# A change to a kernel

A Trainium2 kernel in raw Bass. Each change is traced through the code before it is run; then its result is given, and at the end why.

## The inputs

From the reference program:

~~~python
D_MODEL = 1024
BATCH = 1
SEQ = 2048
DEPTH = 1
DEC_BATCH = 8
DEC_SEQ = 4
PAST_LEN = 2048
PAGE_SIZE = 128
W_GROUP = D_MODEL // 4
D_MIX = 4 * W_GROUP
N_HEADS = 4
HEAD_DIM = W_GROUP // N_HEADS
N_IN_COLS = 9 * W_GROUP
CONV_A = 4
CONV_B = 3
RGLRU_C = 8.0
POOL_WINDOWS = (2, 4, 8, 16)
POOL_BUF = max(POOL_WINDOWS) - 1
POOL_GROUP = W_GROUP // len(POOL_WINDOWS)
D_FF = 4 * D_MODEL
Q_BLOCK = 128
SB_BIAS_INIT = -7.0
ALPHA = (2.0 * DEPTH) ** 0.25
BETA = (8.0 * DEPTH) ** -0.25
LN_EPS = 1e-5
kernel_name = "hybrid_parallel_heads_decode_step"
~~~

The reference program's inputs, by name, type and shape:

~~~text
x_prompt: float32 [1, 2048, 1024]
x_sample: float32 [8, 4, 1024]
cache_k: float32 [1, 160, 128, 4, 64]
cache_v: float32 [1, 160, 128, 4, 64]
state_rglru_h: float32 [1, 8, 256]
state_conv_a: float32 [1, 8, 3, 256]
state_conv_b: float32 [1, 8, 2, 256]
state_pool: float32 [1, 8, 15, 256]
page_table: int32 [8, 16]
ln_in_g: float32 [1024]
ln_in_b: float32 [1024]
w_in: float32 [1, 1024, 2304]
conv_a_w: float32 [1, 4, 256]
conv_a_b: float32 [1, 256]
lru_wa: float32 [1, 4, 64, 64]
lru_ba: float32 [1, 256]
lru_wx: float32 [1, 4, 64, 64]
lru_bx: float32 [1, 256]
lru_lambda: float32 [1, 256]
conv_b_w: float32 [1, 3, 256]
sb_bias: float32 [1, 4]
pool_w: float32 [1, 4, 64, 64]
pool_scale: float32 [1, 256]
w_out: float32 [1, 1024, 1024]
ln1_g: float32 [1, 1024]
ln1_b: float32 [1, 1024]
w_ff1: float32 [1, 1024, 4096]
w_ff2: float32 [1, 4096, 1024]
ln2_g: float32 [1, 1024]
ln2_b: float32 [1, 1024]
~~~

## The kernel

This version passes the check below. Parts that the changes do not touch are left out, as marked.

~~~python
from contextlib import ExitStack, contextmanager
import numpy as np
import concourse.bass as bass
from concourse import mybir
F32 = mybir.dt.float32
F32R = mybir.dt.float32r
I32 = mybir.dt.int32
ACT = mybir.ActivationFunctionType
ALU = mybir.AluOpType
P = 128
D = 1024
KT = D // P
SEQ = 2048
DECB, DECT = 8, 4
SMP = DECB * DECT
TOK = SEQ + SMP
BLK = 416
NB = TOK // BLK
ROW = 104
NR = BLK // ROW
NC_IN = 18
# ... lines 22 to 35 left out
HD = 64
NH = 4
PAGE = 128
NPG = 16
PAST = NPG * PAGE
RING = 4
# ... lines 42 to 44 left out
CHW = 512
# ... lines 46 to 50 left out
X_AT = 0
W_AT = (0, 64, 192)
EPS = 1e-5
# ... lines 54 to 56 left out
XA, GA, XB, GB, GC, Q, K, V, XP = range(9)
ORDER = [(g, c) for g in (XA, GA, XB, GC, GB, XP, K, V, Q) for c in (0, 1)]
AT = {gc: n for n, gc in enumerate(ORDER)}
# ... lines 60 to 63 left out
NATB = NR * NB
XFB = NB * KT // 2
# ... lines 66 to 78 left out
def base_of(b):
    return PRE + STEPS_B * b
# ... lines 81 to 94 left out
def tile_at(n):
    kind, b, q, i = step_at(n)
# ... lines 97 to 103 stand in the diff
    p = 2 * i + q % 2
    if q < 2:
# ... lines 106 to 112 stand in the diff
N_SETS, N_UNITS = len(SETS), 4 * len(SETS)
FIRST = [SETS.index((c, h, c)) for c in range(CH) for h in range(NH)]
FINAL = [SETS.index((c, h, 0)) for c in range(CH) for h in range(NH)]
ALONE = 20
SLOTS = N_UNITS + 4
SHARE = (50, 50, SLOTS - ALONE - 100)
SLOT_AT = {}
for _b, _n in enumerate(SHARE):
# ... lines 121 to 146 stand in the diff
B_IN = [16 * (3 * (n + 1) + (n + 1) // NB) for n in range(2 * NB)]
# ... lines 148 to 151 left out
def p_slot(p):
    return p if p < GRP else SLOT_OF.get(p, p % 2)
def last_p_step(p):
    return P_AT[p, NB - 1] if (p, NB - 1) in P_AT else P_AT[p, NB - 2]
# ... lines 156 to 164 stand in the diff
def v_tiles_done(tau):
    return len(V_AT_STEP) + len([t for t in V_AT_SLOT if t < tau])
TOPS = [t for t in range(N_UNITS) if SETS[t // 4][0] == SETS[t // 4][2]]
# ... lines 168 to 175 left out
def build(nc, x_all, w_all, pvec, lnp, rows2, gates_a, gates_x, poolw, sbh, sbr, masks, ident_d, ck, cv, ptab,
          st_h, st_a, st_b, st_p, y_out, kv_out, so_out):
    ctx = ExitStack()
    with ctx:
        def sb(name, shape, dt=F32, stack=ctx):
            return stack.enter_context(nc.sbuf_tensor(name, shape, dt))
        def sb_at(name, shape, dt, mod, stack=ctx):
            short = (mod - (nc.sbuf_base + 31) // 32 * 32) % LINES
            if short:
                sb(f"before_{name}", [P, short // 4], F32, stack)
            return sb(name, shape, dt, stack)
        def sem(name):
            return ctx.enter_context(nc.semaphore(name))
        proj_d = nc.dram_tensor("proj_scratch", (NC_IN, P, TOK), F32, kind="Internal").ap()
# ... lines 190 to 192 left out
        PS = ctx.enter_context(nc.psum_tensor("PS", [P, 8, 512], F32))
        ident = sb("ident", [P, P])
# ... lines 195 to 197 left out
        ln_gb = sb("ln_gb", [P, 4, KT])
# ... lines 199 to 202 left out
        bn = sb("bn", [P, 4, 2, 6])
        mv = sb("mv", [P, 4, 2])
        var = sb("var", [P, 4])
        std = sb("std", [P, 4])
        rstd = sb("rstd", [P, 4])
        nmr = sb("nmr", [P, 4])
# ... lines 209 to 214 left out
            stage = sb("stage", [P, STG, BLK], F32, e1)
# ... lines 216 to 261 left out
        with ExitStack() as e:
            ah = sb_at("a_hi", [P, KT, BLK], F32R, X_AT, e)
            al = sb("a_lo", [P, KT, BLK], F32R, e)
            xr = sb("x_residual", [P, KT, BLK], F32, e)
            acc = sb("mlp_sum", [P, KT, BLK], F32, e)
            hh = sb("h_hi", [P, KT, BLK], F32R, e)
            hl = sb("h_lo", [P, KT, BLK], F32R, e)
            hf = sb("h_full", [P, 2, BLK], F32, e)
# ... lines 270 to 283 stand in the diff
                kqs = sb("qkv_sample", [P, 6, SMP], F32, e4)
                knw = sb("k_new_hi_lo", [P, 2, 2, SMP], F32R, e4)
                vnw = sb("v_new_hi_lo", [SMP, 2, 2 * P], F32R, e4)
# ... lines 287 to 306 left out
                nat3 = sb("nat3", [P, NR, D], F32, e3)
# ... lines 308 to 319 left out
        def w_hi(n):
# ... lines 321 to 326 stand in the diff
            return raw[:, n % 2, :].rearrange("p (k h c) -> p h k c", h=2, c=P)
# ... lines 328 to 334 left out
        s_ve, s_std, s_nmr = sem("var_made"), sem("std_made"), sem("nmr_made")
        s_nat, s_natv = sem("tile_normalised"), sem("tile_normalised_by_vector")
        s_root = sem("root_tried")
        s_xr0 = [sem(f"first_rows_in{n}") for n in range(NR)]
        s_bt = sem("back_transposed")
        s_xh, s_xl = sem("x_hi_made"), sem("x_lo_made")
        s_pst, s_ev1 = sem("proj_step_done"), sem("proj_evacuated")
# ... lines 342 to 366 left out
        s_qin, s_qhi, s_qlo = sem("q_in"), sem("q_hi_made"), sem("q_lo_made")
        s_kin2, s_khi, s_klo = sem("k_in"), sem("k_hi_made"), sem("k_lo_made")
        s_vin2, s_vtr, s_vhi, s_vlo = sem("v_in"), sem("v_transposed"), sem("v_hi_made"), sem("v_lo_made")
        s_vts, s_vin3 = sem("v_tile_stored"), sem("v_tile_in")
        s_z, s_sn, s_car, s_scan2, s_w = sem("z_done"), sem("sn_made"), sem("carry_set"), sem("scan_made"), sem("w_made")
# ... lines 372 to 376 left out
        s_yh, s_yl = sem("y_hi_made"), sem("y_lo_made")
        s_step, s_oev, s_ft = sem("step_done"), sem("outproj_evacuated"), sem("forward_transposed")
        s_r, s_hf, s_hh, s_hl = sem("relu_made"), sem("h_full_made"), sem("h_hi_made"), sem("h_lo_made")
# ... lines 380 to 390 stand in the diff
        def place_free(eng, other, b, k):
# ... lines 392 to 395 left out
            if b == NB - 1 and i >= 2:
                eng.wait_ge(s_t1st[i - 2], 16 * NB)
                eng.wait_ge(other, b * KT + k - 3)
# ... lines 399 to 404 stand in the diff
        def page_loads(eng, u):
            m = u % 32
            src = ck if u < 32 else cv
# ... lines 408 to 418 left out
            def up(self, ins):
                ins.then_inc(self.sem, 1)
                self.n += 1
            def sync(self):
                wait_apart(self.eng, self.sem, self.base + self.n)
            def op(self, ins):
                self.up(ins)
                self.sync()
# ... lines 427 to 436 left out
        def _(sp):
# ... lines 438 to 504 left out
            def stored(g, half, c):
                if c < 2:
                    for d in range(c * CHW // BLK, (c * CHW + CHW - 1) // BLK + 1):
                        j = P_AT[P_OF[g, half], d]
                        sp.wait_ge(s_stg[j % STG], 16 * (j // STG + 1))
# ... lines 510 to 515 stand in the diff
                for half in range(2):
                    sp.dma_start(qst[HD * half:HD * half + HD, :], rows).then_inc(s_qin, 16)
# ... lines 518 to 523 stand in the diff
                for half in range(2):
                    sp.dma_start(kst[HD * half:HD * half + HD, :], rows).then_inc(s_kin2, 16)
            def load_v_rows(m):
                a, pair = divmod(m, 2)
                stored(V, pair, a)
# ... lines 529 to 535 stand in the diff
                sp.wait_ge(s_vlo, m + 1)
# ... lines 537 to 562 left out
            def load_x1(b):
                if b:
                    sp.wait_ge(s_fev, (b - 1) * FT + KT)
# ... lines 566 to 572 stand in the diff
                    sp.wait_ge(s_glo, SUNITS)
# ... lines 574 to 584 left out
            def sample_inputs():
                sp.wait_ge(s_yc_st, 16 * CH * NH)
                sp.wait_ge(s_pt, 16)
                for c in range(2):
                    for n, src in enumerate((proj_d[AT[Q, c]], kv_out[c], kv_out[2 + c])):
                        sp.dma_start(kqs[:, 2 * n + c, :], src[:, SEQ:TOK]).then_inc(s_kqs, 16)
            def sample_pages(u):
                if u == 0:
# ... lines 593 to 599 stand in the diff
                    for tau in p_taus(j, half):
# ... lines 601 to 625 left out
            for n in range(N_STEPS):
                b, r = divmod(n - PRE, STEPS_B)
                if b == 3:
                    if r == 9:
                        for u in range(0, RING, 2):
                            sample_pages(u)
# ... lines 632 to 641 stand in the diff
                    attention(SLOT_AT[n])
                if n < PRE:
# ... lines 644 to 667 left out
        def _(pe):
# ... lines 669 to 722 left out
            def scores(t):
                v, i, w, top = unit(t)
                if i == 0:
                    pe.wait_ge(s_klo, v + 1)
                    if v in FIRST:
                        pe.wait_ge(s_qlo, FIRST.index(v) + 1)
# ... lines 729 to 737 stand in the diff
# ... lines 738 to 874 left out
            def dense(n, groups=range(KT)):
# ... lines 876 to 886 left out
                out = PS[:, (N_P + n) % 3, 0:BLK]
                for g in groups:
# ... lines 889 to 901 stand in the diff
                        elif kind == "up" and q == 0:
                            pe.wait_ge(s_xl, (NB + b) * KT + k + 1)
# ... lines 904 to 913 left out
            def last_tiles(half):
                for m in range(3):
# ... lines 916 to 923 left out
# ... lines 924 to 930 stand in the diff
# ... lines 931 to 937 left out
            def first_half(src):
                for j in range(NR):
# ... lines 940 to 964 stand in the diff
                pe.matmul(out, lmean[:, :], lhl[:, 0, :], start=True, stop=False)
                pe.matmul(out, lmean[:, :], lhl[:, 1, :], start=False, stop=True).then_inc(s_stat, 1)
# ... lines 967 to 973 left out
            for j in range(NB * GRP, N_P):
                if j - 1 in A_AT:
# ... lines 976 to 982 stand in the diff
                    attention(tau)
# ... lines 984 to 995 stand in the diff
# ... lines 996 to 1012 left out
# ... lines 1013 to 1019 stand in the diff
            def split_hi(p):
                act.wait_ge(s_raw[p % 2], 16 * (p // 2 + 1))
                if p >= 4:
                    act.wait_ge(s_pst, last_p_step(freed_by(p)) + 1)
# ... lines 1024 to 1031 stand in the diff
            def block_norm(b):
                act.wait_ge(s_nmr, b + 1)
                for j in (0, 2):
                    row = x_rows(b)[0:ROW, j, :]
# ... lines 1036 to 1094 left out
            def d_act(n):
                act.wait_ge(s_dgp, n + 1)
                if n:
                    act.wait_ge(s_mst[2], 16 * n)
# ... lines 1099 to 1112 stand in the diff
            def sigmoids(t):
                v, i, w, top = unit(t)
                c, h, a = SETS[v]
                act.wait_ge(s_z, t + 1)
                if t == 0:
                    act.wait_ge(s_pst, P_AT[NC_IN - 1, 1] + 1)
                if t >= 3:
                    act.wait_ge(s_tr, t - 2)
                act.activation(sP[:, t % 3, 0:w], PS[:, 6, 0:w], ACT.Sigmoid, scale=HD ** -0.5, bias=bias_h[:, h:h + 1])
                if t >= 5:
                    act.wait_ge(s_w, t - 4)
                    act.wait_ge(s_car, t)
                act.activation(nP[:, t % 5, 0:w], PS[:, 6, 0:w], ACT.Sigmoid, scale=-HD ** -0.5, bias=nbias_h[:, h:h + 1]).then_inc(s_sn, 1)
# ... lines 1126 to 1131 stand in the diff
                act.activation(wth[:, 0:nj, i * P:(i + 1) * P], PS[:, 5 + 2 * (t % 2), 0:w].rearrange("p (j q) -> p j q", q=P),
                               ACT.Copy).then_inc(s_wth, 1)
            def low_part(w):
                act.wait_ge(s_av, FINAL[w] + 1)
                if w:
# ... lines 1137 to 1145 stand in the diff
                if tau % 4 == 2 and (tau + 2) // 4 < N_SETS:
# ... lines 1147 to 1158 left out
            def hidden(n):
# ... lines 1160 to 1162 left out
# ... lines 1163 to 1169 stand in the diff
                wait_apart(act, s_hf, f + 1)
# ... lines 1171 to 1177 stand in the diff
# ... lines 1178 to 1182 left out
                act.activation(ah[:, k:k + 2, :], yin[:, k:k + 2, :], ACT.Copy).then_inc(s_yh, 1)
            def row_std(e):
# ... lines 1185 to 1230 stand in the diff
                else:
# ... lines 1232 to 1286 left out
            for j in range((NB - 1) * GRP, N_P):
                if j == NB * GRP:
                    act.wait_ge(s_const, CONST_ALL)
                    act.wait_ge(s_lam, 1)
                    own.up(act.activation(lam[:, :, 1], lam[:, :, 0], ACT.Exp, scale=-1.0))
# ... lines 1292 to 1298 stand in the diff
                    if half and j in V_AT_STEP:
                        round_v(V_AT_STEP[j])
# ... lines 1301 to 1313 left out
            for n in range(N_STEPS + 1):
# ... lines 1315 to 1324 left out
                    hi_ahead(n + 2)
# ... lines 1326 to 1365 stand in the diff
            own = Tally(dve, s_dve)
            def split_lo(p):
                dve.wait_ge(s_wh, p + 1)
                dve.tensor_tensor(halves(wp_lo(p)), raw_halves(p), halves(wp_hi(p)).bitcast(F32), ALU.subtract).then_inc(s_wl, 1)
# ... lines 1370 to 1427 left out
            def op(ins):
                own.up(ins)
                own.sync()
# ... lines 1431 to 1529 left out
            def d_mix(n):
# ... lines 1531 to 1564 left out
                if b == 0:
# ... lines 1566 to 1569 left out
                    op(dve.tensor_tensor(d5[:, 0:16], d5[:, 0:16], x[:, BUFP:BUFP + 16], ALU.subtract))
# ... lines 1571 to 1580 stand in the diff
                                  vmk[:, :, :, 0:HD].bitcast(F32), ALU.subtract).then_inc(s_vlo, 1)
# ... lines 1582 to 1623 left out
            def result(n):
# ... lines 1625 to 1627 left out
                if kind == "out":
                    if o == 0:
                        dve.wait_ge(s_x1in, 16 * (b + 1))
                    dve.scalar_tensor_tensor(out=xr[:, o, :], in0=xr[:, o, :], scalar=ALPHA, in1=ps, op0=ALU.mult,
# ... lines 1632 to 1640 stand in the diff
                    dve.tensor_tensor(acc[:, o, :], acc[:, o, :], ps, ALU.add).then_inc(s_fev, 1)
# ... lines 1642 to 1650 left out
            def row_var(e):
# ... lines 1652 to 1658 left out
                dve.tensor_scalar(var[0:ROW, j:j + 1], mv[0:ROW, j, 1:2], EPS, None, ALU.add).then_inc(s_ve, 1)
            def row_rstd(e):
# ... lines 1661 to 1698 stand in the diff
                    own.up(dve.bn_stats(bn[0:ROW, j, 1, :], PS[0:ROW, 4 + j, :]))
# ... lines 1700 to 1704 left out
                for j in js:
                    for half in range(2):
                        row = nat3[0:ROW, j, half * 512:half * 512 + 512]
                        src = PS[0:ROW, 4 + j, :] if half else row
# ... lines 1709 to 1723 left out
            def norm1_stream(b, o):
                dve.wait_ge(s_oev, b * KT + o + 1)
                if o == 0:
                    own.up(dve.memset(lmean[:, :].bitcast(F32), 1.0 / D))
                    return
                so_far = xr[:, 0, :] if o == 1 else lsum[:, :]
                dve.scalar_tensor_tensor(out=ldev[:, :], in0=so_far, scalar=-1.0 / o, in1=xr[:, o, :], op0=ALU.mult,
                                         op1=ALU.add).then_inc(s_del, 1)
                ins = dve.tensor_tensor(lsum[:, :], so_far, xr[:, o, :], ALU.add)
                if o < KT - 1:
                    op(ins)
# ... lines 1735 to 1741 stand in the diff
                        op(ins)
# ... lines 1743 to 1753 stand in the diff
                for k in ks:
# ... lines 1755 to 1764 stand in the diff
                    dve.scalar_tensor_tensor(out=xr[:, k, :], in0=xr[:, k, :], scalar=ln_gb[:, 2, k:k + 1], in1=lrs[:, :],
                                             op0=ALU.mult, op1=ALU.mult).then_inc(s_lny, 1)
            def norm1_x_lo(b, ks):
                for k in ks:
# ... lines 1769 to 1785 stand in the diff
                row = nat3[0:ROW, j, :]
# ... lines 1787 to 1882 left out
            for j in range(NB * GRP + 1, N_P):
# ... lines 1884 to 1891 left out
                if j == FIN_AT:
                    own.sync()
# ... lines 1894 to 1900 stand in the diff
                    if half and j in V_AT_STEP:
                        round_v(V_AT_STEP[j])
                    for tau in p_taus(j, half):
                        if tau:
                            scan(tau - 1)
# ... lines 1906 to 1911 stand in the diff
                tau = SLOT_AT.get(n, -1)
                b, r = divmod(n - PRE, STEPS_B)
                if 0 <= b < NB - 1 and r == 56:
# ... lines 1915 to 1970 stand in the diff
                token_half(0, m)
# ... lines 1972 to 2133 left out
~~~

## The check

Each version is built for the chip and then run in the instruction-level simulator with its race detector on. The run must end, and the outputs must be finite and agree with the reference within bounds. A version can fail by a data race, a semaphore race, a deadlock, NaN or inf, wrong values, a read of memory that it has not written, or a refusal by the build. The simulator fills memory that was never written with NaN and refuses most reads of bytes that still belong to an earlier tile.

## Change 1, to the kernel above

~~~diff
--- before.py
+++ after.py
@@ -97,7 +97,7 @@
     if kind == "out":
         return NC_IN + i
     if kind == "late":
-        return AT[V, i]
+        return AT[LATES[i]]
     if kind == "up":
         f = KT * q + i
         return f + (26 if f < 8 else 26 if f < 16 else 42)
@@ -106,7 +106,9 @@
         return 42 + p
     return p + (74 if p < 4 else 82)
 STEPS_B = FT + FT + KT
-PRE = KT + 2
+LATES = [(g, c) for g in (K, Q, V) for c in (0, 1)]
+LATE = len(LATES)
+PRE = KT + LATE
 N_STEPS = PRE + NB * STEPS_B - KT
 CH = SEQ // CHW
 SETS = [(c, h, a) for c in range(CH) for h in range(NH) for a in range(c, -1, -1)]
@@ -121,26 +123,29 @@
     for _j in range(_n):
         SLOT_AT[base_of(_b) + 8 + _j] = ALONE + sum(SHARE[:_b]) + _j
 ROWS2 = (1, 2, 4, 6)
-STAT_AT = {base_of(b) + r: (b + 1, which) for b in range(NB - 1) for which, r in enumerate((65, 67))}
+def norm1_from(b):
+    return base_of(b - 1) + 64 if b else KT
+NORM1_AT = {norm1_from(b) + d: (b, d) for b in range(NB) for d in range(1 - KT, 6)}
 KORD = (0, 1, 2, 3, 6, 7, 4, 5)
 NEED = (4, 8, 12, 16, 16)
 GRP = 4
 FIN = NC_IN - GRP
 P_STEPS = [(p, b) for b in range(NB) for p in range(GRP)]
-P_STEPS += [(p, b) for p in range(GRP, FIN) for b in range(NB)]
-P_STEPS += [(p, b) for b in range(NB) for p in range(FIN, NC_IN) if b < NB - 1 or p < NC_IN - 2]
+P_STEPS += [(p, b) for p in range(GRP, FIN - 2) for b in range(NB)]
+P_STEPS += [(p, b) for p in range(FIN - 2, FIN) for b in range(NB - 1)]
+P_STEPS += [(p, b) for b in (1, 0, 2, 3) for p in range(FIN, NC_IN)]
 N_P = len(P_STEPS)
 P_AT = {pb: j for j, pb in enumerate(P_STEPS)}
 FIN_AT = P_AT[FIN, 0]
 STG = 4
 STORES = [16 * len(range(u, N_P, STG)) for u in range(STG)]
 PORD = [(XA, 0), (GA, 0), (XA, 1), (GA, 1), (XB, 0), (GC, 0), (GB, 0), (XP, 0), (XB, 1), (GC, 1), (GB, 1), (XP, 1)] + [
-    (g, c) for g in (K, Q, V) for c in (0, 1)]
+    (K, 0), (K, 1), (Q, 0), (V, 0), (Q, 1), (V, 1)]
 P_OF = {gc: p for p, gc in enumerate(PORD)}
 A_AT = {21 + 3 * n: n for n in range(2 * NB)}
 B_AT = {j: n for n, j in enumerate((37, 40, 43, 46, 49, 55, 57, 59, 61, 63))}
 D_AT = {j: n for n, j in enumerate((50, 52, 54, 56, 58, 60, 62, 64, 66, 68))}
-SPLIT = {16: 4, 17: 5, 24: 6, 29: 7, 34: 8, 39: 9, 44: 10, 49: 11, 54: 12, 59: 13, 64: 14, 66: 15, 67: 16, 69: 17, 84: 18, 86: 19}
+SPLIT = {16: 4, 17: 5, 24: 6, 29: 7, 34: 8, 39: 9, 44: 10, 49: 11, 54: 12, 59: 13, 63: 14, 65: 15, 66: 16, 67: 17, 82: 18, 83: 19}
 SLOT_OF = {14: 0, 15: 3, 16: 2, 17: 1, 18: 2, 19: 0}
 FREED = {4: 0, 5: 1, 14: 12, 15: 3, 16: 2, 17: 13, 18: 16, 19: 14}
 A_IN = [16 * (2 * (n // 2 + 1) + 2 * len([m for m in range(n % 2, n + 1, 2) if m % NB == NB - 1])) for n in range(2 * NB)]
@@ -156,9 +161,10 @@
 def freed_by(p):
     return FREED.get(p, p - 2)
 def p_taus(j, half):
-    tau = 2 * (j - 78) + 1 + half
-    return [tau] if 0 <= tau < ALONE else []
-V_AT_STEP = {78: 0, 81: 1, 83: 2}
+    tau = 2 * (j - FIN_AT - 7) + 1 + half
+    last = [ALONE - 1] if (j, half) == (N_P - 1, 1) else []
+    return [tau] + last if 0 <= tau else []
+V_AT_STEP = {FIN_AT + 7: 0, FIN_AT + 10: 1, FIN_AT + 12: 2}
 V_AT_SLOT = {24: 3, 40: 4, 60: 5, 80: 6, 110: 7}
 def v_made(h, a):
     return 2 * a + h // 2
@@ -270,14 +276,16 @@
             ptb = sb("ptb", [1, DECB * NPG], I32, e)
             sb("behind_ptb", [P, 2 * BLK - P], F32, e)
             with ExitStack() as e4:
+                wth = sb_at("wT_hi", [P, 4, CHW], F32R, X_AT, e4)
+                wtl = sb("wT_lo", [P, 4, CHW], F32R, e4)
+                vhl = sb("v_hi_lo", [P, 4, P], F32R, e4)
+                qs1 = sb("q_hi_lo_1", [P, CHW], F32R, e4)
+                sb("behind_q_hi_lo_1", [P, CHW], F32, e4)
                 khl = sb("k_hi_lo", [P, 2, 2, CHW], F32R, e4)
                 vmk = sb("v_made", [P, 2, 4, P], F32R, e4)
-                vhl = sb("v_hi_lo", [P, 4, P], F32R, e4)
-                qs = sb("q_hi_lo", [P, 2, CHW], F32R, e4)
+                qs0 = sb("q_hi_lo_0", [P, CHW], F32R, e4)
+                sP = sb("s_prompt", [P, 3, CHW], F32, e4)
                 nP = sb("n_prompt", [P, 5, CHW + 1], F32, e4)
-                sP = sb("s_prompt", [P, 3, CHW], F32, e4)
-                wth = sb_at("wT_hi", [P, 4, CHW], F32R, X_AT, e4)
-                wtl = sb("wT_lo", [P, 4, CHW], F32R, e4)
             with ExitStack() as e4:
                 ghl = sb("pages_hi_lo", [P, 2, 2, 4 * 2 * P], F32R, e4)
                 sS = sb("s_sample", [P, PAST + SMP], F32, e4)
@@ -321,6 +329,8 @@
             return whl[n % 3 - 1] if n % 3 else wc, 0
         def w_lo(n):
             return whl[n % 3 - 1] if n % 3 else wc, 1
+        def q_of(w):
+            return qs1 if w % 2 else qs0
         def halves(w):
             return bass.AP(w[0], w[1] * HALF, [[WT, P], [ODD, 2], [P, KT // 2], [1, P]])
         def raw_halves(n):
@@ -380,11 +390,11 @@
         s_fev = sem("mlp_evacuated")
         s_xfa, s_xfd = sem("x_full_even_made"), sem("x_full_odd_made")
         s_row, s_out, s_so = sem("row_scaled"), sem("y_stored"), sem("state_stored")
-        s_fh, s_fc, s_natd = sem("first_half_transposed"), sem("first_half_copied"), sem("first_half_normalised")
+        s_fh, s_fc = sem("first_half_transposed"), sem("first_half_copied")
         s_row2 = sem("last_half_rows_scaled")
         s_gb = sem("gb_in")
         s_hstep, s_hev = sem("token_half_done"), sem("token_half_summed")
-        s_lev, s_late = sem("late_evacuated"), sem("late_stored")
+        s_lev, s_late = sem("late_evacuated"), [sem(f"late_stored{n}") for n in range(STG)]
         s_sum, s_spr, s_del, s_sq = sem("ln_sum_made"), sem("ln_spread_made"), sem("ln_deviation_made"), sem("ln_deviation_squared")
         s_lhi, s_llo, s_stat = sem("ln_hi_made"), sem("ln_lo_made"), sem("ln_mean_or_variance_done")
         s_lve, s_lsd, s_lny, s_xfin = sem("ln_eps_added"), sem("ln_root_made"), sem("ln_scaled"), sem("x_residual_made")
@@ -399,6 +409,9 @@
             elif b:
                 eng.wait_ge(s_t1st[i], 16 * b)
                 eng.wait_ge(other, (b - 1) * KT + k + 1)
+        def late_stored(eng, done):
+            for u in range(STG):
+                eng.wait_ge(s_late[u], 16 * len(range(u, done, STG)))
         def wait_apart(eng, sem, value):
             eng.wait_ge(sem, value)
             eng.nop(nofuse=True)
@@ -510,6 +523,8 @@
             def load_q(w):
                 c, h = divmod(w, NH)
                 stored(Q, h // 2, c)
+                if c == CH - 1:
+                    late_stored(sp, LATE)
                 rows = proj_d[AT[Q, h // 2], HD * (h % 2):HD * (h % 2) + HD, c * CHW:(c + 1) * CHW]
                 if w:
                     sp.wait_ge(s_qlo, w)
@@ -518,6 +533,8 @@
             def load_k(v):
                 c, h, a = SETS[v]
                 stored(K, h // 2, a)
+                if a == CH - 1:
+                    late_stored(sp, LATE)
                 rows = kv_out[h // 2, HD * (h % 2):HD * (h % 2) + HD, a * CHW:(a + 1) * CHW]
                 if v:
                     sp.wait_ge(s_klo, v)
@@ -529,7 +546,7 @@
                 if m:
                     sp.wait_ge(s_vts, 16 * m)
                 if a == CH - 1:
-                    sp.wait_ge(s_late, 32)
+                    late_stored(sp, LATE)
                 rows = vmk[:, 0, :, :].rearrange("p j c -> p (j c)").bitcast(F32)
                 sp.dma_start(rows, kv_out[2 + pair, :, a * CHW:(a + 1) * CHW]).then_inc(s_vin2, 16)
             def store_v_tile(m):
@@ -566,7 +583,7 @@
                 sp.dma_start(xr[:, :, :], x1_d[:, :, cols(b)].rearrange("k p t -> p k t")).then_inc(s_x1in, 16)
             def load_y(b):
                 if b == 1:
-                    sp.wait_ge(s_bt, NB * KT + KT)
+                    sp.wait_ge(s_lny, KT)
                 if b > 1:
                     sp.wait_ge(s_out, 16 * NR * (b - 1))
                 if b == NB - 1:
@@ -593,7 +610,7 @@
                     sp.wait_ge(s_out, 16 * NR * 3)
                 page_loads(sp, u)
             for j in range((NB - 1) * GRP, N_P):
-                if j == FIN_AT + 7:
+                if j == FIN_AT + 6:
                     load_q(1)
                     load_k(1)
                 for half in range(2):
@@ -632,10 +649,12 @@
                     for u in range(RING, SUNITS, 2):
                         if r == (K_AT + (u - RING) // 2 if u < 32 + RING else V_AT + (u - 36) // 2):
                             sample_pages(u)
-                if n - KT in (2, 3):
+                if 0 <= n - KT - 2 < LATE:
                     i = n - KT - 2
+                    g, c = LATES[i]
+                    dst = proj_d[AT[g, c]] if g == Q else kv_out[2 * (g == V) + c]
                     sp.wait_ge(s_lev, i + 1)
-                    sp.dma_start(kv_out[2 + i, :, (NB - 1) * BLK:], stage[:, i, :]).then_inc(s_late, 16)
+                    sp.dma_start(dst[:, (NB - 1) * BLK:], stage[:, i % STG, :]).then_inc(s_late[i % STG], 16)
                 if n + 4 < N_STEPS:
                     load_weights(n + 4)
                 if n in SLOT_AT:
@@ -729,9 +748,9 @@
                 if t:
                     pe.wait_ge(s_sn, t)
                 c, h, a = SETS[v]
-                q = qs[:, (c * NH + h) % 2, i * P:(i + 1) * P]
-                pe.matmul(PS[:, 6, 0:w], q, khl[:, v % 2, 0, 0:w], start=True, stop=False)
-                pe.matmul(PS[:, 6, 0:w], q, khl[:, v % 2, 1, 0:w], start=False, stop=True).then_inc(s_z, 1)
+                q = q_of(c * NH + h)[:, i * P:(i + 1) * P]
+                pe.matmul(PS[:, 6, 0:w], q, khl[:, 1 - v % 2, 0, 0:w], start=True, stop=False)
+                pe.matmul(PS[:, 6, 0:w], q, khl[:, 1 - v % 2, 1, 0:w], start=False, stop=True).then_inc(s_z, 1)
             def turn(t):
                 v, i, w, top = unit(t)
                 pe.wait_ge(s_w, t + 1)
@@ -889,13 +908,9 @@
                     k = order[g]
                     if b == 3 and n >= base_of(3) and g == 4:
                         sample(n - base_of(3), 1)
-                    if n == KT and g == 2:
-                        pe.wait_ge(s_oev, KT)
-                        second_half(xr, 0)
-                    if n == KT + 1 and g == 4:
-                        norm1_back(range(4))
-                    if n in STAT_AT and g == 2:
-                        norm1_stat(*STAT_AT[n])
+                    for which, at in ((0, (1, 0)), (1, (2, 2))):
+                        if n in NORM1_AT and (NORM1_AT[n][1], g) == at:
+                            norm1_stat(NORM1_AT[n][0], which)
                     if i == 0:
                         if kind == "down":
                             pe.wait_ge(s_hl, b * FT + q * KT + k + 1)
@@ -924,7 +939,7 @@
                     for k in range(KT):
                         if half and m == 0 and k == KT // 2:
                             pe.wait_ge(s_hev, 3)
-                            second_half(acc, NR, (0, 1))
+                            second_half(acc, (0, 1))
                         w_h, w_l = w_at(w_hi(n), k), w_at(w_lo(n), k)
                         pe.matmul(out, w_h, hh[:, k, cols], start=(k == 0), stop=False)
                         pe.matmul(out, w_h, hl[:, k, cols], start=False, stop=False)
@@ -940,25 +955,14 @@
                     for k in range(4):
                         ins = pe.transpose(PS[0:ROW, 4 + j, k * P:(k + 1) * P], src[:, k, j * ROW:(j + 1) * ROW], ident[:, :])
                     ins.then_inc(s_fh, 1)
-            def second_half(src, done, js=range(NR)):
+            def second_half(src, js):
                 for j in js:
-                    pe.wait_ge(s_fc, done + j + 1)
+                    pe.wait_ge(s_fc, j + 1)
                     for k in range(4):
                         ins = pe.transpose(PS[0:ROW, 4 + j, k * P:(k + 1) * P], src[:, 4 + k, j * ROW:(j + 1) * ROW], ident[:, :])
                     ins.then_inc(s_ft, 1)
-            def norm1_back(ks):
-                for k in ks:
-                    if k < 4:
-                        pe.wait_ge(s_natd, NR)
-                        pe.wait_ge(s_nat, NATB + k + 1)
-                    else:
-                        pe.wait_ge(s_xfd if k % 2 else s_xfa, XFB + (k - 4) // 2 + 1)
-                    for j in range(NR):
-                        ins = pe.transpose(PS[:, 4 + k % 4, j * ROW:(j + 1) * ROW], nat3[0:ROW, j, k * P:(k + 1) * P],
-                                           ident[0:ROW, 0:ROW])
-                    ins.then_inc(s_bt, 1)
             def norm1_stat(b, which):
-                pe.wait_ge(s_llo, 2 * (b - 1) + which + 1)
+                pe.wait_ge(s_llo, 2 * b + which + 1)
                 if which == 0 and b == NB - 1:
                     pe.wait_ge(s_yse, 4)
                 out = PS[:, 4 + 2 * which, 0:BLK]
@@ -976,7 +980,7 @@
                     a_gates(A_AT[j - 1])
                 if j - 2 in D_AT:
                     d_product(D_AT[j - 2])
-                if j == FIN_AT + 7:
+                if j == FIN_AT + 6:
                     pe.wait_ge(s_agev, 4 * NB)
                     pe.wait_ge(s_dev, 2 * NB)
                 for tau in p_taus(j, 0):
@@ -984,12 +988,8 @@
                 project(j, p_taus(j, 1))
             for n in range(N_STEPS):
                 b, r = divmod(n - PRE, STEPS_B)
-                if n == KT - 3:
+                if n == KT:
                     attention_paused(ALONE)
-                    pe.wait_ge(s_oev, 4)
-                    first_half(xr)
-                if n == PRE:
-                    norm1_back(range(4, KT))
                 if n == N_STEPS - 3:
                     pe.wait_ge(s_fev, NB * FT - 4)
                     first_half(acc)
@@ -1013,7 +1013,7 @@
             last_tiles(0)
             last_tiles(1)
             pe.wait_ge(s_hev, 6)
-            second_half(acc, NR, (2, 3))
+            second_half(acc, (2, 3))
         @block.scalar
         def _(act):
             own = Tally(act, s_act)
@@ -1024,8 +1024,6 @@
                 if p == FIN + 1:
                     act.wait_ge(s_mst[0], 16 * 2 * NB)
                 act.activation(halves(wp_hi(p)), raw_halves(p), ACT.Copy).then_inc(s_wh, 1)
-            def norm(src, dst, j, col):
-                act.activation(dst, src, ACT.Identity, bias=nmr[0:ROW, col:col + 1], scale=rstd[0:ROW, col:col + 1]).then_inc(s_nat, 1)
             def block_std(b):
                 act.wait_ge(s_ve, b + 1)
                 act.activation(std[0:ROW, :], var[0:ROW, :], ACT.Sqrt).then_inc(s_std, 1)
@@ -1099,14 +1097,18 @@
                 act.activation(d6[:, :], PS[:, 5, 0:BLK], ACT.Copy, bias=0.0, scale=pv[:, n // NB, PSC:PSC + 1]).then_inc(s_dev, 1)
             def round_q(w):
                 act.wait_ge(s_qin, 32 * (w + 1))
+                if w == 1:
+                    act.wait_ge(s_pst, P_AT[NC_IN - 1, 0] + 1)
                 if w >= 2:
                     act.wait_ge(s_z, 4 * FIRST[w - 1])
-                act.activation(qs[:, w % 2, :], qst[:, :], ACT.Copy).then_inc(s_qhi, 1)
+                act.activation(q_of(w)[:, :], qst[:, :], ACT.Copy).then_inc(s_qhi, 1)
             def round_k(v):
                 act.wait_ge(s_kin2, 32 * (v + 1))
+                if v == 1:
+                    act.wait_ge(s_pst, P_AT[NC_IN - 1, 0] + 1)
                 if v >= 2:
                     act.wait_ge(s_z, 4 * (v - 1))
-                act.activation(khl[:, v % 2, 0, :], kst[:, :], ACT.Copy).then_inc(s_khi, 1)
+                act.activation(khl[:, 1 - v % 2, 0, :], kst[:, :], ACT.Copy).then_inc(s_khi, 1)
             def round_v(m):
                 act.wait_ge(s_vtr, m + 1)
                 act.activation(vmk[:, :, :, 0:HD], PS[:, 4, :].rearrange("p (j h d) -> p h j d", h=2, d=HD), ACT.Copy).then_inc(s_vhi, 1)
@@ -1126,6 +1128,8 @@
             def round_w(t):
                 v, i, w, top = unit(t)
                 act.wait_ge(s_tr, t + 1)
+                if t == 0:
+                    act.wait_ge(s_pst, P_AT[NC_IN - 1, 0] + 1)
                 if i == 0 and v:
                     act.wait_ge(s_av, v)
                 nj = w // P
@@ -1137,9 +1141,11 @@
                     act.wait_ge(s_yc, w)
                 act.activation(ytm[:, :], PS[HD:P, 3, :], ACT.Copy).then_inc(s_ylow, 1)
             def attention(tau):
+                if tau == 2:
+                    sigmoids(tau)
                 if 2 <= tau < N_UNITS + 2:
                     round_w(tau - 2)
-                if tau < N_UNITS:
+                if tau != 2 and tau < N_UNITS:
                     sigmoids(tau)
                 if tau % 4 == 1 and (tau + 3) // 4 in FIRST:
                     round_q(FIRST.index((tau + 3) // 4))
@@ -1163,7 +1169,7 @@
                 if f >= 2:
                     act.wait_ge(s_hl, f - 1)
                 if f == 0:
-                    act.wait_ge(s_late, 32)
+                    late_stored(act, LATE)
                 act.activation(hf[:, f % 2, :], PS[:, (N_P + n) % 3, 0:BLK], ACT.Relu).then_inc(s_r, 1)
                 wait_apart(act, s_r, f + 1)
                 act.activation(hf[:, f % 2, :], hf[:, f % 2, :], ACT.Square).then_inc(s_hf, 1)
@@ -1171,7 +1177,9 @@
                 act.activation(hh[:, i, :], hf[:, f % 2, :], ACT.Copy).then_inc(s_hh, 1)
             def late_out(i):
                 act.wait_ge(s_step, KT + i + 1)
-                act.activation(stage[:, i, :], PS[:, (N_P + KT + i) % 3, 0:BLK], ACT.Copy).then_inc(s_lev, 1)
+                if i >= STG:
+                    act.wait_ge(s_late[i % STG], 16 * (i // STG))
+                act.activation(stage[:, i % STG, :], PS[:, (N_P + KT + i) % 3, 0:BLK], ACT.Copy).then_inc(s_lev, 1)
             def split_y(b, g):
                 k = KORD[2 * g]
                 act.wait_ge(s_yin2 if k == 4 else s_yin, 16 * (b + 1) if k == 4 else 32 * (b + 1))
@@ -1185,46 +1193,43 @@
                 j = e % NR
                 act.wait_ge(s_ve, NB + e + 1)
                 act.activation(std[0:ROW, j:j + 1], var[0:ROW, j:j + 1], ACT.Sqrt).then_inc(s_std, 1)
-            def half_copies(done):
+            def half_copies():
                 for j in range(NR):
-                    act.wait_ge(s_fh, done + j + 1)
+                    act.wait_ge(s_fh, j + 1)
                     act.activation(nat3[0:ROW, j, 0:512], PS[0:ROW, 4 + j, :], ACT.Copy).then_inc(s_fc, 1)
-            def half_norms(e, n1):
-                act.wait_ge(s_ve, NB + e + NR)
-                act.activation(std[0:ROW, :], var[0:ROW, :], ACT.Sqrt).then_inc(s_std, NR)
-                act.wait_ge(s_nmr, NB + n1 + NR)
-                for j in range(NR):
-                    norm(PS[0:ROW, 4 + j, :], nat3[0:ROW, j, 512:D], j, j)
             def norm1_square(b, o):
-                act.wait_ge(s_del, KT * (b - 1) + o)
+                act.wait_ge(s_del, KT * b + o)
                 act.activation(lspr[:, :] if o == 1 else lsq[:, :], ldev[:, :], ACT.Square,
                                scale=(o / (o + 1.0) if o < KT else KT) ** 0.5).then_inc(s_sq, 1)
             def norm1_hi(b, which):
-                act.wait_ge(s_spr if which else s_sum, b)
+                act.wait_ge(s_spr if which else s_sum, b + 1)
                 act.activation(lhl[:, 0, :], lspr[:, :] if which else lsum[:, :], ACT.Copy).then_inc(s_lhi, 1)
             def norm1_root(b):
-                act.wait_ge(s_lve, b)
+                act.wait_ge(s_lve, b + 1)
                 act.activation(lrs[:, :], lrs[:, :], ACT.Sqrt).then_inc(s_lsd, 1)
             def norm1_x_hi(b, ks):
                 for k in ks:
-                    act.wait_ge(s_lny, (b - 1) * KT + k + 1)
+                    act.wait_ge(s_lny, b * KT + k + 1)
                     act.activation(ah[:, k, :], xr[:, k, :], ACT.Identity, bias=ln_gb[:, 3, k:k + 1]).then_inc(s_xh, 1)
             def norm1_x_whole(b, ks):
                 for k in ks:
                     act.wait_ge(s_xl, (NB + b) * KT + k + 1)
                     act.activation(xr[:, k, :], xr[:, k, :], ACT.Identity, bias=ln_gb[:, 3, k:k + 1]).then_inc(s_xfin, 1)
-            def norm1_back(ks):
-                for k in ks:
-                    if k % 2 == 0:
-                        act.wait_ge(s_bt, NB * KT + k + 1)
-                        act.activation(xr[:, k, :], PS[:, 4 + k % 4, 0:BLK], ACT.Identity, bias=ln_gb[:, 3, k:k + 1],
-                                       scale=ln_gb[:, 2, k:k + 1]).then_inc(s_xfa, 1)
-                        wait_apart(act, s_xfa, XFB + k // 2 + 1)
-                    else:
-                        act.wait_ge(s_xfd, XFB + k // 2 + 1)
-                    act.activation(ah[:, k, :], xr[:, k, :], ACT.Copy).then_inc(s_xh, 1)
+            def norm1(b, d):
+                if d == 0:
+                    norm1_hi(b, 0)
+                if 2 - KT <= d <= 1:
+                    norm1_square(b, d + KT - 1)
+                if d == 1:
+                    norm1_hi(b, 1)
+                if d == 2:
+                    norm1_root(b)
+                if d == 3:
+                    norm1_x_hi(b, range(6))
+                if d == 4:
+                    norm1_x_hi(b, (6, 7))
             def norm2_std(b, j):
-                row_std(NR * (b + 1) + j)
+                row_std(NR * b + j)
             def z_low(e):
                 if e < 2:
                     act.wait_ge(s_zd, 1)
@@ -1292,7 +1297,7 @@
                     act.wait_ge(s_lam, 2)
                     own.up(act.activation(lam[:, :, 3], lam[:, :, 2], ACT.Ln))
                     act.wait_ge(s_lam, 3)
-                if j == FIN_AT + 7:
+                if j == FIN_AT + 6:
                     round_q(0)
                     round_k(0)
                 for half in range(2):
@@ -1326,40 +1331,21 @@
                 if n in SLOT_AT:
                     attention(SLOT_AT[n])
                 b, r = divmod(n - PRE, STEPS_B)
-                if n == KT - 3:
-                    act.wait_ge(s_yl, 4)
-                    half_copies(0)
-                    act.activation(std[0:ROW, :], ident[0:ROW, 0:NR], ACT.Sqrt).then_inc(s_root, 1)
-                    wait_apart(act, s_root, 2)
-                if n == KT:
-                    half_norms(0, 0)
-                if n == KT + 1:
-                    norm1_back(range(4))
-                if n == PRE:
-                    norm1_back(range(4, KT))
+                if n in NORM1_AT:
+                    norm1(*NORM1_AT[n])
                 if n == N_STEPS - 3:
                     act.wait_ge(s_out, 16 * NR * (NB - 1))
-                    half_copies(NR)
+                    half_copies()
                 if b >= 0 and n < N_STEPS:
                     if b < NB - 1 and r == 55:
                         for g in range(3):
                             split_y(b + 1, g)
-                    if b < NB - 1 and r == 64:
-                        norm1_hi(b + 1, 0)
-                    if b < NB - 1 and 58 <= r <= 65:
-                        norm1_square(b + 1, r - 57)
-                    if b < NB - 1 and r == 65:
-                        norm1_hi(b + 1, 1)
-                    if b < NB - 1 and r == 67:
-                        norm1_root(b + 1)
-                    if b < NB - 1 and r in (68, 69):
-                        norm1_x_hi(b + 1, range(4 * r - 272, 4 * r - 268))
-                    if b >= 1 and 1 <= r <= 4:
+                    if 1 <= r <= 4:
                         norm1_x_whole(b, (2 * r - 2, 2 * r - 1))
                     if b >= 1 and r in ROWS2:
                         norm2_std(b - 1, ROWS2.index(r))
             for js in ((0, 1), (2, 3)):
-                act.wait_ge(s_ve, NB + NR * NB + js[1] + 1)
+                act.wait_ge(s_ve, NB + NR * (NB - 1) + js[1] + 1)
                 act.activation(std[0:ROW, js[0]:js[1] + 1], var[0:ROW, js[0]:js[1] + 1], ACT.Sqrt).then_inc(s_std, 2)
         @block.vector
         def _(dve):
@@ -1571,10 +1557,10 @@
                 dve.sem_inc(s_dmean, 1)
             def round_q(w):
                 dve.wait_ge(s_qhi, w + 1)
-                dve.tensor_tensor(qs[HD:P, w % 2, :], qst[HD:P, :], qs[HD:P, w % 2, :].bitcast(F32), ALU.subtract).then_inc(s_qlo, 1)
+                dve.tensor_tensor(q_of(w)[HD:P, :], qst[HD:P, :], q_of(w)[HD:P, :].bitcast(F32), ALU.subtract).then_inc(s_qlo, 1)
             def round_k(v):
                 dve.wait_ge(s_khi, v + 1)
-                dve.tensor_tensor(khl[:, v % 2, 1, :], kst[:, :], khl[:, v % 2, 0, :].bitcast(F32), ALU.subtract).then_inc(s_klo, 1)
+                dve.tensor_tensor(khl[:, 1 - v % 2, 1, :], kst[:, :], khl[:, 1 - v % 2, 0, :].bitcast(F32), ALU.subtract).then_inc(s_klo, 1)
             def round_v(m):
                 dve.wait_ge(s_vhi, m + 1)
                 dve.tensor_tensor(vmk[:, :, :, HD:P], PS[:, 4, :].rearrange("p (j h d) -> p h j d", h=2, d=HD),
@@ -1632,9 +1618,8 @@
                                              op1=ALU.add).then_inc(s_oev, 1)
                 elif q == 0:
                     if o == 0 and b:
-                        dve.wait_ge(s_ft, NR * (b + 1))
-                    if b:
-                        dve.wait_ge(s_xfin, (b - 1) * KT + o + 1)
+                        dve.wait_ge(s_ft, NR * b)
+                    dve.wait_ge(s_xfin, b * KT + o + 1)
                     dve.scalar_tensor_tensor(out=acc[:, o, :], in0=xr[:, o, :], scalar=ALPHA, in1=ps, op0=ALU.mult,
                                              op1=ALU.add).then_inc(s_fev, 1)
                 else:
@@ -1661,38 +1646,17 @@
                 j = e % NR
                 dve.wait_ge(s_std, NB + e + 1)
                 op(dve.reciprocal(rstd[0:ROW, j:j + 1], std[0:ROW, j:j + 1]))
-            def half_stats(done):
+            def half_stats():
                 for j in range(NR):
-                    dve.wait_ge(s_fc, done + j + 1)
+                    dve.wait_ge(s_fc, j + 1)
                     own.up(dve.bn_stats(bn[0:ROW, j, 0, :], nat3[0:ROW, j, 0:512]))
-            def half_rstd(e):
-                for j in range(NR):
-                    dve.wait_ge(s_ft, e + j + 1)
-                    own.up(dve.bn_stats(bn[0:ROW, j, 1, :], PS[0:ROW, 4 + j, :]))
-                own.sync()
-                for j in range(NR):
-                    own.up(dve.bn_aggr(mv[0:ROW, j, :], bn[0:ROW, j, :, :]))
-                own.sync()
-                dve.tensor_scalar(var[0:ROW, :], mv[0:ROW, :, 1], EPS, None, ALU.add).then_inc(s_ve, NR)
-                dve.wait_ge(s_std, NB + e + NR)
-                op(dve.reciprocal(rstd[0:ROW, :], std[0:ROW, :]))
-            def half_nmr(n1):
-                dve.scalar_tensor_tensor(out=nmr[0:ROW, :], in0=mv[0:ROW, :, 0], scalar=-1.0, in1=rstd[0:ROW, :], op0=ALU.mult,
-                                         op1=ALU.mult).then_inc(s_nmr, NR)
-                dve.wait_ge(s_nmr, NB + n1 + NR)
-            def norm1_halves():
-                half_rstd(0)
-                half_nmr(0)
-                for j in range(NR):
-                    row = nat3[0:ROW, j, 0:512]
-                    dve.tensor_scalar(row, row, rstd[0:ROW, j:j + 1], nmr[0:ROW, j:j + 1], ALU.mult, ALU.add).then_inc(s_natd, 1)
             def token_half(half, m):
                 cols = slice(2 * ROW * half, 2 * ROW * half + 2 * ROW)
                 dve.wait_ge(s_hstep, 3 * half + m + 1)
                 dve.tensor_tensor(acc[:, KT - 3 + m, cols], acc[:, KT - 3 + m, cols], PS[:, last_bank(half, m), cols],
                                   ALU.add).then_inc(s_hev, 1)
             def last_rows(js, between):
-                e = NR * NB
+                e = NR * (NB - 1)
                 two = slice(js[0], js[1] + 1)
                 for j in js:
                     dve.wait_ge(s_ft, e + j + 1)
@@ -1735,7 +1699,7 @@
                 else:
                     ins.then_inc(s_sum, 1)
             def norm1_spread(b, o):
-                dve.wait_ge(s_sq, KT * (b - 1) + o)
+                dve.wait_ge(s_sq, KT * b + o)
                 if o > 1:
                     ins = dve.tensor_tensor(lspr[:, :], lspr[:, :], lsq[:, :], ALU.add)
                     if o < KT:
@@ -1743,11 +1707,11 @@
                     else:
                         ins.then_inc(s_spr, 1)
             def norm1_lo(b, which):
-                dve.wait_ge(s_lhi, 2 * (b - 1) + which + 1)
+                dve.wait_ge(s_lhi, 2 * b + which + 1)
                 dve.tensor_tensor(lhl[:, 1, :], lspr[:, :] if which else lsum[:, :], lhl[:, 0, :].bitcast(F32),
                                   ALU.subtract).then_inc(s_llo, 1)
             def norm1_between(b):
-                dve.wait_ge(s_stat, 2 * (b - 1) + 1)
+                dve.wait_ge(s_stat, 2 * b + 1)
                 dve.scalar_tensor_tensor(out=ldev[:, :], in0=lsum[:, :], scalar=1.0 / KT, in1=PS[:, 4, 0:BLK], op0=ALU.mult,
                                          op1=ALU.subtract).then_inc(s_del, 1)
             def norm1_centre(b, ks):
@@ -1755,10 +1719,10 @@
                     own.up(dve.tensor_tensor(xr[:, k:k + 2, :], xr[:, k:k + 2, :],
                                              bass.AP(PS, 4 * 512, [[8 * 512, P], [0, 2], [1, BLK]]), ALU.subtract))
             def norm1_eps(b):
-                dve.wait_ge(s_stat, 2 * b)
+                dve.wait_ge(s_stat, 2 * b + 2)
                 dve.tensor_scalar(lrs[:, :], PS[:, 6, 0:BLK], EPS, None, ALU.add).then_inc(s_lve, 1)
             def norm1_rstd(b):
-                dve.wait_ge(s_lsd, b)
+                dve.wait_ge(s_lsd, b + 1)
                 op(dve.reciprocal(lrs[:, :], lrs[:, :]))
             def norm1_scale(b, ks):
                 for k in ks:
@@ -1769,17 +1733,34 @@
                     dve.wait_ge(s_xh, (NB + b) * KT + k + 1)
                     dve.scalar_tensor_tensor(out=al[:, k, :], in0=xr[:, k, :], scalar=ln_gb[:, 3, k:k + 1],
                                              in1=ah[:, k, :].bitcast(F32), op0=ALU.add, op1=ALU.subtract).then_inc(s_xl, 1)
-            def norm1_back(ks):
-                for k in ks:
-                    if k % 2:
-                        dve.wait_ge(s_bt, NB * KT + k + 1)
-                        dve.tensor_scalar(xr[:, k, :], PS[:, 4 + k % 4, 0:BLK], ln_gb[:, 2, k:k + 1], ln_gb[:, 3, k:k + 1],
-                                          ALU.mult, ALU.add).then_inc(s_xfd, 1)
-                for k in ks:
-                    dve.wait_ge(s_xh, NB * KT + k + 1)
-                    dve.tensor_tensor(al[:, k, :], xr[:, k, :], ah[:, k, :].bitcast(F32), ALU.subtract).then_inc(s_xl, 1)
+            def norm1_early(b, d):
+                if d <= 0:
+                    norm1_stream(b, d + KT - 1)
+                if d == 1:
+                    norm1_between(b)
+                    norm1_centre(b, (0,))
+                    norm1_spread(b, KT)
+            def norm1_behind_split(b, d):
+                if d == 0:
+                    norm1_lo(b, 0)
+                if 2 - KT <= d <= 0:
+                    norm1_spread(b, d + KT - 1)
+                if d == 1:
+                    norm1_lo(b, 1)
+                if d == 2:
+                    norm1_eps(b)
+                    norm1_centre(b, (2, 4))
+                    norm1_rstd(b)
+                    norm1_centre(b, (6,))
+                if d == 3:
+                    norm1_scale(b, range(6))
+                if d == 4:
+                    norm1_scale(b, (6, 7))
+                    norm1_x_lo(b, range(4))
+                if d == 5:
+                    norm1_x_lo(b, range(4, KT))
             def norm2_row(b, j):
-                e = NR * (b + 1) + j
+                e = NR * b + j
                 row_var(e)
                 row_rstd(e)
                 bank = 4 + 2 * (j % 2)
@@ -1894,7 +1875,7 @@
                     dve.sem_inc(s_sodone, 1)
                 if j - 1 in SPLIT:
                     split_lo(SPLIT[j - 1])
-                if j == FIN_AT + 7:
+                if j == FIN_AT + 6:
                     round_q(0)
                     round_k(0)
                 for half in range(2):
@@ -1906,6 +1887,7 @@
                         attention(tau)
                 if j >= N_P - 3:
                     split_y(0, j - (N_P - 3))
+            split_lo(SPLIT[N_P - 1])
             lo_ahead(2)
             split_y(0, 3)
             for n in range(N_STEPS + 1):
@@ -1915,56 +1897,27 @@
                     split_y(b + 1, 3)
                 if n and n - 1 < N_STEPS - 3 and step_at(n - 1)[0] in ("out", "down"):
                     result(n - 1)
-                if 0 <= b < NB - 1 and 57 <= r <= 64:
-                    norm1_stream(b + 1, r - 57)
+                if n in NORM1_AT:
+                    norm1_early(*NORM1_AT[n])
                 if 1 <= tau < N_UNITS + 1:
                     scan(tau - 1)
                 if n and step_at(n - 1)[0] == "up":
                     hidden_lo(n - 1)
                 if b == 3:
                     sample(r)
-                if 0 <= b < NB - 1 and r == 67:
-                    norm1_eps(b + 1)
                 if n:
                     lo_ahead(n + 2)
                 if tau >= 0:
                     attention(tau)
                 b, r = divmod(n - PRE, STEPS_B)
-                if n == KT - 3:
-                    half_stats(0)
-                if n == KT:
-                    norm1_halves()
-                if n == KT + 1:
-                    norm1_back((0, 1))
-                    norm1_back((2, 3))
-                if n == PRE:
-                    norm1_back((4, 5))
-                    norm1_back((6, 7))
+                if n in NORM1_AT:
+                    norm1_behind_split(*NORM1_AT[n])
                 if n == N_STEPS - 3:
-                    half_stats(NR)
+                    half_stats()
                 if b >= 0 and n < N_STEPS:
                     if b < NB - 1 and r == 55:
                         for g in range(3):
                             split_y(b + 1, g)
-                    if b < NB - 1:
-                        if r == 64:
-                            norm1_lo(b + 1, 0)
-                        if 58 <= r <= 64:
-                            norm1_spread(b + 1, r - 57)
-                        if r == 65:
-                            norm1_between(b + 1)
-                            norm1_centre(b + 1, (0,))
-                            norm1_spread(b + 1, KT)
-                            norm1_centre(b + 1, (2,))
-                        if r == 66:
-                            norm1_lo(b + 1, 1)
-                            norm1_centre(b + 1, (4, 6))
-                        if r == 67:
-                            norm1_rstd(b + 1)
-                        if r in (68, 69):
-                            norm1_scale(b + 1, range(4 * r - 272, 4 * r - 268))
-                        if r in (69, 70):
-                            norm1_x_lo(b + 1, range(4 * r - 276, 4 * r - 272))
                     if b >= 1 and r in ROWS2:
                         norm2_row(b - 1, ROWS2.index(r))
             for m in range(3):
~~~

### Trace

1. Hunks in diff order.
 - `tile_at`: late tiles come from `AT[LATES[i]]`. `LATES` holds six (K, Q, V) pairs, and `PRE` goes from KT+2 to KT+6.
 - `STAT_AT` becomes `NORM1_AT`, keyed by step, for all blocks.
 - `P_STEPS`: p 12 and 13 lose block 4, and the final group takes blocks in the order `(1, 0, 2, 3)`. `PORD` and `SPLIT` change with it.
 - `p_taus` and `V_AT_STEP` are now relative to `FIN_AT`, and `p_taus` gains `last`.
 - SBUF: `qs` splits into `qs0` and `qs1`, and the `e4` tensors are reordered from X_AT.
 - Semaphores: `s_natd` goes, and `s_late` becomes four.
 - SP: late waits in `load_q`, `load_k` and `load_v_rows`; `load_q(1)` and `load_k(1)` at `FIN_AT + 6`; six late stores.
 - PE, ACT, DVE: `khl` parity is flipped, new `s_pst` waits appear, the old block-0 `norm1_back` path is removed, and the streamed norm serves b = 0.

2. Late list. The unprinted body of `step_at` gives `kind == "late"`. With i = 0..5, `AT[LATES[i]]` is (K,0),(K,1),(Q,0),(Q,1),(V,0),(V,1). The projection loop drops block 4 for p = 12..17, which in `PORD` are K0, K1, Q0, V0, Q1, V1. The same six columns are dropped and picked up, so the sets agree.

3. Late staging. `late_out(i)` writes `stage[:, i % STG, :]`. For i = 4 it waits `s_late[0] >= 16`, and for i = 5 `s_late[1] >= 16`. `late_stored(eng, 6)` waits 32, 32, 16, 16 over four semaphores. SP increments `s_late[i % STG]`: i = 0,4 / 1,5 / 2 / 3. The values match, and each semaphore has one DMA in flight at a time because i = 4 is copied only after the store of i = 0.

4. Streamed norm for b = 0. `norm1_from(0) = KT = 8`, so d = -7..5 is n = 1..13. With PRE = 14 the last piece ends before the first up step. `norm1_stream(0, d + 7)` covers o = 0..7 and waits `s_oev >= o + 1`. For b = 1, d = -7 falls at r = 57, the former place. Counters: `norm1_square` waits `KT*b + o`, and per block `s_del` gets seven increments from the stream plus one from `norm1_between`, eight in all. `s_stat` gets two per block: `norm1_between` waits 2b+1 and `norm1_eps` 2b+2. These add up.

5. Removed waits. `half_stats` and `half_copies` now count from 0, and `half_copies` is called once, so `s_fh` and `s_fc` run 1..4. `result` waits `s_xfin >= b*KT + o + 1` for every b, and ACT now runs `norm1_x_whole` for b = 0 at r = 1..4. The removed wait on `s_ft` for b = 0 has no remaining producer before it. In `norm2_row`, `e = NR*b + j` starts at 0, matching the dropped block-0 increments of `s_ve` and `s_std`.

6. Length of the projection. TOK = 2080, so NB = 5. First part: 5·4 = 20 steps, j = 0..19. Then p = 4..11 over five blocks: 40 steps, j = 20..59. Then p = 12, 13 over four blocks: 8 steps, j = 60..67. Then four blocks by four p: 16 steps, j = 68..83. So N_P = 84.

7. Where is `FIN_AT`? Its line is context: `FIN_AT = P_AT[FIN, 0]` with FIN = 14. In the order `(1, 0, 2, 3)`, block 1 occupies j = 68..71 and block 0 j = 72..75. Hence (14, 0) is at j = 72, so FIN_AT = 72 rather than the first final step, 68.

8. Do the taus still cover 0..19? `tau = 2 * (j - FIN_AT - 7) + 1 + half` is `2*(j - 79) + 1 + half`.
 - First: j = 78, half 1 gives 0. j = 79 gives 1 and 2.
 - Middle: j = 81 gives 5 and 6.
 - Last: j = 83 half 0 gives 9; half 1 gives 10, and `last` appends `ALONE - 1` = 19.

 The list is 0..10 and then 19. `ALONE = 20` is unchanged, and `SLOT_AT` starts from ALONE, so taus 11 to 18 belong to no step. In the old code 2·(j−78)+1+half with N_P = 88 gave 0..19 without a gap.

9. Could a gap be harmless? ACT's `attention(19)` calls `round_w(17)` first, whose first line is `act.wait_ge(s_tr, t + 1)`, that is `s_tr >= 18`. By its name `s_tr` is raised from `turn(t)`, which begins with `pe.wait_ge(s_w, t + 1)`; the increment itself is left out. On PE, `scores(t)` has `if t: pe.wait_ge(s_sn, t)`, so `scores(19)` needs 19. The one printed increment of `s_sn` is in `sigmoids`, called once per tau below N_UNITS. After taus 0..10 it is 11. The next `sigmoids` on ACT's queue is number 19, behind the wait for `s_tr >= 18`.

10. Can PE advance `s_tr` to 18 first? PE's `attention` body is left out, but any `turn(t)` with a t near 18 needs `s_w` near that value. DVE's scan calls run as `scan(tau - 1)`: tau 1..10 give scans 0..9, and the next is `scan(18)`. About ten units are made, while 18 turns are demanded. ACT waits for turns, turns wait for weights, and weights wait for sigmoids queued on ACT behind the wait. The Trainium skill states ACT and DVE are strict FIFO, so the later sigmoid cannot pass.

11. A second sign: `V_AT_STEP = {79: 0, 82: 1, 84: 2}`. Key 84 is outside range(N_P), so `if half and j in V_AT_STEP` never calls `round_v(2)`, while `v_tiles_done` counts three from that table. `sp.wait_ge(s_vlo, m + 1)` for the missing tile would also lack its increment.

12. Is something earlier broken? `SPLIT[67] = 17` frees p 13, whose last step is j = 67, and the first use of p 17 is j = 71, so that fits. `SPLIT[82] = 18` frees p 16, last at j = 82; `SPLIT[83] = 19` frees p 14, last at j = 80. DVE's added `split_lo(SPLIT[N_P - 1])` reads key 83, which exists. For memory, `sigmoids(0)` waits P_AT[17, 1]+1 = 72, and `round_w(0)`, `round_q(1)` and `round_k(1)` wait P_AT[17, 0]+1 = 76; the first rounds sit at j = 78, later than both. The exact x-block bytes underneath are left out, but the printed waits raise no earlier fault.

13. Weighing: the gap in taus is arithmetic and holds on every schedule. It is met at the last projection step, before the dense steps. The missing third v tile points the same way. The forecast is that ACT, PE and DVE stop on one another around tau 19 and the run never ends.

Verdict before the run: it deadlocks (chance of passing: 4 in 100).

### Result

The version deadlocked.

~~~text
DeadlockException: Deadlock detected!
simulate(): machine quiescent with 10 timeline(s) still parked — deadlock:
  Core 0: PE waits for ACT, ACT waits for PE.
  Core 0: PE is stuck at I-6078 (Matmult, kernel.py:752): sn_made (Sem197) is 11 and must be >= 19. ACT I-19450 (Activation, kernel.py:1127) would add 1, but comes 4 instructions after I-19444, where ACT is stuck; 140 more instructions would add to it.
  Core 0: ACT is stuck at I-19444 (Activation, kernel.py:1136): w_transposed (Sem202) is 9 and must be >= 18. PE I-6083 (Matmult, kernel.py:760) would add 1, but comes 4 instructions after I-6078, where PE is stuck; 142 more instructions would add to it.
  Core 0: SP is stuck at I-431 (EventSemaphore, just before kernel.py:561): v_tile_stored (Sem194) is 32 and must be >= 48. SP I-538 (DMACopy, kernel.py:555) would add 16, but comes 57 instructions after this wait, on the same engine; 4 more instructions would add to it.
  Core 0: DVE is stuck at I-25139 (EventSemaphore, just before kernel.py:1575): sn_made (Sem197) is 11 and must be >= 19. ACT I-19450 (Activation, kernel.py:1127) would add 1, but comes 4 instructions after I-19444, where ACT is stuck; 140 more instructions would add to it.
  Core 0: PL is stuck at I-29276 (RegisterMove, just before kernel.py:2014): sn_made (Sem197) is 11 and must be >= 12. ACT I-19450 (Activa
~~~

## Trying a fix

Steps 7 to 9 found it: `FIN_AT` is 72, not 68, so taus 11 to 18 vanish; hence PE's `sn_made` 11 against 19 and ACT's `w_transposed` 9 against 18. Step 11 explains SP's 32 against 48. One definition, taking block 1, mends every use.

~~~diff
--- before.py
+++ after.py
@@ -137,5 +137,5 @@
 N_P = len(P_STEPS)
 P_AT = {pb: j for j, pb in enumerate(P_STEPS)}
-FIN_AT = P_AT[FIN, 0]
+FIN_AT = P_AT[FIN, 1]
 STG = 4
 STORES = [16 * len(range(u, N_P, STG)) for u in range(STG)]
~~~

With `FIN_AT` 68, tau 0 falls at j = 74, and j = 83 gives 17, then 18 and 19: no gap. The v tiles sit at 75, 78 and 80. `sigmoids(0)` needs 72 steps and `round_w(0)` 76, at j = 75. The risk is that those waits now bind inside step 75, and that the state's `s_sodone` moves to j = 68, where the last `D_AT` entry lies. The `tau == 2` reordering fits this placement, so passing is likelier. Chance of passing: 81 in 100.

The patched version read memory that it had not written, or went out of bounds.

~~~text
RuntimeError: Attempt to read data for sbuf tensor ptb (id: 66) accessed memory that's potentially conflicting with
  - stage (line 187, 
~~~

### A second try, on top of the first

The deadlock of the first try is gone, and a fault that it hid shows. The message, which is cut, says that a read of `ptb` meets bytes belonging to `stage`. `ptb` and `behind_ptb` fill 2 * BLK floats directly behind `hf`, itself two slots long; as `hidden` waits for the late stores before writing `hf`, `hf` likely covers slots 0 and 1 of `stage`, and `ptb` starts slot 2. The old kernel staged late tiles 0 and 1 only. `late_out` now writes `stage[:, i % STG, :]` for six tiles, so tiles 2 and 3 likely overwrite the page table, loaded earlier in a left-out line. A repair can keep late tiles in slots 0 and 1, with their semaphores and waits counted over two. Moving `ptb` would disturb the layout behind it.

~~~diff
--- before.py
+++ after.py
@@ -109,4 +109,5 @@
 LATES = [(g, c) for g in (K, Q, V) for c in (0, 1)]
 LATE = len(LATES)
+LSTG = 2
 PRE = KT + LATE
 N_STEPS = PRE + NB * STEPS_B - KT
@@ -395,5 +396,5 @@
         s_gb = sem("gb_in")
         s_hstep, s_hev = sem("token_half_done"), sem("token_half_summed")
-        s_lev, s_late = sem("late_evacuated"), [sem(f"late_stored{n}") for n in range(STG)]
+        s_lev, s_late = sem("late_evacuated"), [sem(f"late_stored{n}") for n in range(LSTG)]
         s_sum, s_spr, s_del, s_sq = sem("ln_sum_made"), sem("ln_spread_made"), sem("ln_deviation_made"), sem("ln_deviation_squared")
         s_lhi, s_llo, s_stat = sem("ln_hi_made"), sem("ln_lo_made"), sem("ln_mean_or_variance_done")
@@ -411,6 +412,6 @@
                 eng.wait_ge(other, (b - 1) * KT + k + 1)
         def late_stored(eng, done):
-            for u in range(STG):
-                eng.wait_ge(s_late[u], 16 * len(range(u, done, STG)))
+            for u in range(LSTG):
+                eng.wait_ge(s_late[u], 16 * len(range(u, done, LSTG)))
         def wait_apart(eng, sem, value):
             eng.wait_ge(sem, value)
@@ -655,5 +656,5 @@
                     dst = proj_d[AT[g, c]] if g == Q else kv_out[2 * (g == V) + c]
                     sp.wait_ge(s_lev, i + 1)
-                    sp.dma_start(dst[:, (NB - 1) * BLK:], stage[:, i % STG, :]).then_inc(s_late[i % STG], 16)
+                    sp.dma_start(dst[:, (NB - 1) * BLK:], stage[:, i % LSTG, :]).then_inc(s_late[i % LSTG], 16)
                 if n + 4 < N_STEPS:
                     load_weights(n + 4)
@@ -1178,7 +1179,7 @@
             def late_out(i):
                 act.wait_ge(s_step, KT + i + 1)
-                if i >= STG:
-                    act.wait_ge(s_late[i % STG], 16 * (i // STG))
-                act.activation(stage[:, i % STG, :], PS[:, (N_P + KT + i) % 3, 0:BLK], ACT.Copy).then_inc(s_lev, 1)
+                if i >= LSTG:
+                    act.wait_ge(s_late[i % LSTG], 16 * (i // LSTG))
+                act.activation(stage[:, i % LSTG, :], PS[:, (N_P + KT + i) % 3, 0:BLK], ACT.Copy).then_inc(s_lev, 1)
             def split_y(b, g):
                 k = KORD[2 * g]
~~~

Slots 2 and 3 then keep what the page table load put there. Each of the two semaphores counts three stores, 48 in all, one in flight at a time. The new risk is a cycle: `late_out(2)` waits for store 0, which SP issues at n = KT + 2 after needing only `s_lev` at 1, so no cycle shows. A third hidden fault, or another party in the cut message, remains possible; passing is somewhat likelier than not. Chance of passing: 66 in 100.

The patched version passed the check.

The run bears out both patches together; the first did not pass alone, the second was not run without the first, and nothing was run on a chip. The second rests on left-out lines for the place of `stage` and the table's load. It cures the overwrite; all six late tiles remain, but each copy from tile 2 on waits for the store two before, where the change had only tiles 4 and 5 wait, for the store four before. On "tiles 2 and 3 likely overwrite the page table": `ptb` is `[1, DECB * NPG]`, so tile 3 meets `behind_ptb`. No other place to mend shows.

## Why change 1 failed

Two rules decide the case. The first comes from the code: an engine's queue is in order, so a unit left out of the step table can never be made up behind a wait that counts it. Before the change `FIN_AT` named the first step of the final group, and the taus ran without a gap up to `ALONE`. The Trainium skill's page on debugging hangs names unsatisfiable semaphore waits as a cause, so a chip would hang too (not run).

The second comes from the check: memory shared by two tensors must not be written through one while the other's data is still to be read. The late semaphores order copies and stores of `stage` among themselves and say nothing of `ptb`. Before the change only two late tiles were staged, which likely left the table's bytes alone. With the first fault mended alone, a chip would likely take page numbers from projection values, with nothing to refuse the read.

The trace in hindsight. The forecast of a deadlock was right. Steps 7 and 8 decided it and hold; step 9 named both stuck waits exactly.

Steps 9 and 10 rested on left-out lines for the increment of `s_tr` and for PE's `attention`; the message bears out the circle of PE and ACT. Step 10 closed it through the turns and the weights, and step 13 counted DVE in it; in the message PE is parked earlier, in `scores`, and DVE waits on `sn_made` but is no part of the circle named. Step 11 expected a starved `s_vlo` wait; the message shows SP parked on `v_tile_stored` instead, and says nothing of `s_vlo`. In the patched version all three V keys lie below 84.

The trace missed the second fault. Step 3 matched the values of the late semaphores but did not ask what else lies in the two slots of `stage` that the change newly uses for late tiles. Step 12 left the x-block bytes open; the patched version passed with that layout.

To carry over. When a change reorders a step table, recompute every anchor taken from a fixed entry of it, and list the derived unit numbers to the loop's last trip to see that they run without a gap up to the next table's start. When a change uses more slots of a buffer, or uses them later than before, ask also which tensors share those bytes and until when they are read.
